# Start-up order of the first x^T tile, and the closing residual add, RMS norm and store reworked around PSUM

A Trainium2 kernel in raw Bass, reviewed for correctness before it was run.

## The reference

~~~python
import jax, jax.numpy as jnp
from jax import lax
import numpy as np
D_MODEL = 1024
BATCH = 1
SEQ = 512
DEPTH = 1
EPS = 1e-6
SGU_CHUNK = 128
SGU_GROUPS = 8
SGU_WIDTH = D_MODEL
SGU_GROUP_DIM = SGU_WIDTH // SGU_GROUPS
GLA_HEADS = 4
GLA_DK = D_MODEL // 2
GLA_DV = D_MODEL
GLA_HEAD_DK = GLA_DK // GLA_HEADS
GLA_HEAD_DV = GLA_DV // GLA_HEADS
GLA_LOWRANK = 16
GLA_GATE_NORMALIZER = 16.0
GLA_CHUNK = 64
D_FF = -(-(8 * D_MODEL) // (3 * 256)) * 256
IN_SIZES = (SGU_WIDTH, SGU_WIDTH, GLA_DK, GLA_DK, GLA_DV, GLA_DV, GLA_LOWRANK, D_MODEL, D_MODEL)
IN_COLS = 2 * SGU_WIDTH + 2 * GLA_DK + 2 * GLA_DV + GLA_LOWRANK + 2 * D_MODEL
kernel_name = "hybrid_gmlp_gla_gated_merge"
def rms_norm(x, w):
    xf = x.astype(jnp.float32)
    y = xf * lax.rsqrt(jnp.mean(xf * xf, axis=-1, keepdims=True) + EPS)
    return (y * w.astype(jnp.float32)).astype(x.dtype)
def layer_norm(x, w, b):
    xf = x.astype(jnp.float32)
    mu = jnp.mean(xf, axis=-1, keepdims=True)
    var = jnp.mean(jnp.square(xf - mu), axis=-1, keepdims=True)
    y = (xf - mu) * lax.rsqrt(var + EPS)
    return (y * w.astype(jnp.float32) + b.astype(jnp.float32)).astype(x.dtype)
def chunked_sgu(u, v, ln_w, ln_b, w_s, b_s):
    B, S, _ = v.shape
    n = S // SGU_CHUNK
    v = layer_norm(v, ln_w, ln_b)
    vc = v.reshape(B, n, SGU_CHUNK, SGU_GROUPS, SGU_GROUP_DIM)
    mask = jnp.tril(jnp.ones((SGU_CHUNK, SGU_CHUNK), dtype=bool))
    w = jnp.where(mask[None], w_s, jnp.zeros_like(w_s)).astype(v.dtype)
    mixed = jnp.einsum('gts,bnsgc->bntgc', w, vc) + b_s.T.astype(v.dtype)[:, :, None]
    return u * mixed.reshape(B, S, SGU_WIDTH)
def gla(q, k, v, gk, r, norm_w):
    out_dtype = q.dtype
    B, S, _ = q.shape
    n = S // GLA_CHUNK
    def heads(t, d):
        return t.astype(jnp.float32).reshape(B, n, GLA_CHUNK, GLA_HEADS, d).transpose(0, 3, 1, 2, 4)
    qh = heads(q, GLA_HEAD_DK) * (GLA_HEAD_DK ** -0.5)
    kh = heads(k, GLA_HEAD_DK)
    vh = heads(v, GLA_HEAD_DV)
    g = heads(gk, GLA_HEAD_DK)
    b = jnp.cumsum(g, axis=3)
    b_last = b[:, :, :, -1:, :]
    q_dec = qh * jnp.exp(b)
    k_dec = kh * jnp.exp(-b)
    k_end = kh * jnp.exp(b_last - b)
    mask = jnp.tril(jnp.ones((GLA_CHUNK, GLA_CHUNK), dtype=bool))
    scores = jnp.einsum('bhntd,bhnsd->bhnts', q_dec, k_dec)
    scores = jnp.where(mask, scores, 0.0)
    o_intra = jnp.einsum('bhnts,bhnsv->bhntv', scores, vh)
    kv = jnp.einsum('bhnsd,bhnsv->bhndv', k_end, vh)
    decay = jnp.exp(b_last[:, :, :, 0, :])
    def step(state, inp):
        dec, kv_n = inp
        return dec[..., None] * state + kv_n, state
    s0 = jnp.zeros((B, GLA_HEADS, GLA_HEAD_DK, GLA_HEAD_DV), jnp.float32)
    _, s_prev = lax.scan(step, s0, (jnp.moveaxis(decay, 2, 0), jnp.moveaxis(kv, 2, 0)))
    s_prev = jnp.moveaxis(s_prev, 0, 2)
    o = o_intra + jnp.einsum('bhntd,bhndv->bhntv', q_dec, s_prev)
    o = o * lax.rsqrt(jnp.mean(o * o, axis=-1, keepdims=True) + EPS) * norm_w.astype(jnp.float32)
    o = o.transpose(0, 2, 3, 1, 4).reshape(B, S, GLA_DV)
    return (o * jax.nn.silu(r.astype(jnp.float32))).astype(out_dtype)
def setup_inputs(seed: int = 0) -> dict:
    key = jax.random.key(seed)
    ks = jax.random.split(key, 24)
    L = DEPTH
    nrm = jax.random.normal
    def dense(k, fan_in, fan_out):
        return nrm(k, (L, fan_in, fan_out), jnp.float32) * fan_in ** -0.5
    def gain(k, d):
        return 1.0 + 0.05 * nrm(k, (L, d), jnp.float32)
    return {
        "x": nrm(ks[0], (BATCH, SEQ, D_MODEL), jnp.float32),
        "norm1_w": gain(ks[1], D_MODEL),
        "w_in": dense(ks[2], D_MODEL, IN_COLS),
        "b_in": 0.02 * nrm(ks[3], (L, IN_COLS), jnp.float32),
        "sgu_ln_w": gain(ks[4], SGU_WIDTH),
        "sgu_ln_b": 0.02 * nrm(ks[5], (L, SGU_WIDTH), jnp.float32),
        "sgu_w": 0.5 * SGU_CHUNK ** -0.5 * nrm(ks[6], (L, SGU_GROUPS, SGU_CHUNK, SGU_CHUNK), jnp.float32),
        "sgu_b": 1.0 + 0.1 * nrm(ks[7], (L, SGU_GROUPS, SGU_CHUNK), jnp.float32),
        "w_gk2": dense(ks[8], GLA_LOWRANK, GLA_DK),
        "b_gk": 0.1 * nrm(ks[9], (L, GLA_DK), jnp.float32),
        "gla_norm_w": gain(ks[10], GLA_HEAD_DV),
        "w_branch_a": dense(ks[11], SGU_WIDTH, D_MODEL),
        "w_branch_b": dense(ks[12], GLA_DV, D_MODEL),
        "w_out": dense(ks[13], D_MODEL, D_MODEL),
        "norm2_w": gain(ks[14], D_MODEL),
        "w_ffn_gate": dense(ks[15], D_MODEL, D_FF),
        "w_ffn_up": dense(ks[16], D_MODEL, D_FF),
        "w_ffn_down": dense(ks[17], D_FF, D_MODEL),
        "final_norm_w": 1.0 + 0.05 * nrm(ks[18], (D_MODEL,), jnp.float32),
    }
def reference(x, norm1_w, w_in, b_in, sgu_ln_w, sgu_ln_b, sgu_w, sgu_b, w_gk2, b_gk,
              gla_norm_w, w_branch_a, w_branch_b, w_out, norm2_w, w_ffn_gate, w_ffn_up,
              w_ffn_down, final_norm_w):
    split_points = [int(s) for s in np.cumsum(IN_SIZES)[:-1]]
    h = x
    for l in range(DEPTH):
        xn = rms_norm(h, norm1_w[l])
        proj = xn @ w_in[l] + b_in[l]
        u, v, q, k, vg, r, g_lr, gate_a, gate_b = jnp.split(proj, split_points, axis=-1)
        ya = chunked_sgu(jax.nn.gelu(u), jax.nn.gelu(v), sgu_ln_w[l], sgu_ln_b[l], sgu_w[l], sgu_b[l])
        gk = jax.nn.log_sigmoid((g_lr @ w_gk2[l] + b_gk[l]).astype(jnp.float32)) / GLA_GATE_NORMALIZER
        yb = gla(q, k, vg, gk, r, gla_norm_w[l])
        merged = jax.nn.sigmoid(gate_a) * (ya @ w_branch_a[l]) + jax.nn.sigmoid(gate_b) * (yb @ w_branch_b[l])
        h = h + merged @ w_out[l]
        xn2 = rms_norm(h, norm2_w[l])
        h = h + (jax.nn.silu(xn2 @ w_ffn_gate[l]) * (xn2 @ w_ffn_up[l])) @ w_ffn_down[l]
    return rms_norm(h, final_norm_w)
_drawn_inputs = setup_inputs
def setup_inputs(seed=0):
    import zlib
    import numpy as np
    out = dict(_drawn_inputs(seed))
    spreads = {}
    factors = {'b_in': 3.514,
     'sgu_ln_w': 8.0,
     'sgu_ln_b': 38.011,
     'b_gk': 4.032,
     'gla_norm_w': 3.379,
     'sgu_b': 2.785,
     'norm2_w': 2.834}
    for name, (base, spread) in spreads.items():
        noise = np.random.default_rng([zlib.crc32(name.encode()), seed]).standard_normal(out[name].shape)
        drawn = base * np.exp(spread * noise) if base else spread * noise
        out[name] = __import__('jax').numpy.asarray(drawn.astype(out[name].dtype))
    for name, factor in factors.items():
        out[name] = (out[name] * factor).astype(out[name].dtype)
    return out
~~~

## The kernel before

This version passed the check below.

Parts that the change does not touch are left out, as marked.

~~~python
from contextlib import ExitStack
import numpy as np
import concourse.bass as bass
from concourse import mybir
ALU = mybir.AluOpType
ACT = mybir.ActivationFunctionType
F32 = mybir.dt.float32
F32R = mybir.dt.float32r
BF16 = mybir.dt.bfloat16
U8 = mybir.dt.uint8
P = 128
SEQ = 512
D = 1024
TT = SEQ // P
KD = D // P
HEADS = 4
DK = 128
DV = 256
CHUNK = 64
NCH = SEQ // CHUNK
GROUPS = 8
LOWRANK = 16
DFF = 2816
KF = DFF // P
EPS = 1e-6
GATE_NORM = 16.0
KV_BANKS = (2, 3, 5)
BLK = 2048
HALF = 512
C_U, C_V, C_Q, C_K, C_VG, C_R, C_LR, C_GA, C_GB = 0, 1024, 2048, 2560, 3072, 4096, 5120, 5136, 6160
B_VG = 0
B_QK = 8
B_RU = 12
B_MERGE = 20
B_OUT = B_MERGE + 2
B_FFN = B_OUT + 4
FFN_IT = DFF // 256
PAIRS = FFN_IT - 1
HT = SEQ // 2
DOWN_CHUNKS = 2
DOWN_PAIRS = 2 * DOWN_CHUNKS
K_PLAIN = KD * DOWN_CHUNKS
DOWN_BLKS = KF // 2
PLAIN_BLKS = DOWN_BLKS - K_PLAIN // 2
B_DOWN = B_FFN + 2
N_BLKS = B_DOWN + PLAIN_BLKS
W_MERGE, W_OUT = 20, 36
GATE_PAIRS = 3
BRANCH_PAIRS = 4
MERGE_PAIRS = GATE_PAIRS + BRANCH_PAIRS
LAST_FFN = MERGE_PAIRS + PAIRS
LAST_PAIR = LAST_FFN + DOWN_PAIRS
SKIPPED_MERGE = 2 * MERGE_PAIRS
W_DOWN = B_DOWN + SKIPPED_MERGE + 2 * PAIRS
SKIPPED = SKIPPED_MERGE + 2 * PAIRS + 2 * DOWN_PAIRS
MERGE_LOADS = ((MERGE_PAIRS + 1) // 2 * 16, MERGE_PAIRS // 2 * 16)
N_FORMED, N_HIGH, N_LOW = 11, 12, 9
A_FORMED, A_HIGH, A_LOW, A_REFILL, A_STORED = N_FORMED + 4, N_HIGH + 4, N_LOW + 4, 6, 64
K_QK, K_LR, K_R, K_U, K_GA, K_GB, K_BGK, K_GN, K_N1, K_N2, K_END = 0, 8, 9, 17, 25, 33, 41, 45, 47, 55, 63
SUM_TILES = (20, 18, 16, 18), (18, 20, 20, 18)
SUM_ORDER = (0, 1, 2, 3), (0, 2, 1, 3)
FIRST_SUMS = 6
WARM_UP = 10
KB = 1024
BASE = 16512
def build(nc, x, x_t, wstream, w_lr, cols, vbias, lnw, lnb, sgub, sgu_wt, w_gk2, ident_d, causal_d, finalw, out):
    with ExitStack() as ctx:
        def sb(name, kb, shape, dtype=F32):
            return nc.alloc_sbuf_tensor_at(name, shape, dtype, offset=BASE + int(kb * KB))
        def sem(name):
            return ctx.enter_context(nc.semaphore(name))
# ... lines 72 to 126 left out
        SLOT = {"A11": 181, "S1": 189, "A22": 189, "S2": 197, "S4": 197, "S3": 32, "A12": 40}
# ... lines 128 to 136 left out
        def weights_of(name, c, rows):
            ks, i = slice(4 * (int(name[2]) - 1), 4 * int(name[2])), int(name[1]) - 1
            return wd[c][:, ks, i * HT:(i + 1) * HT] if rows else wp[c][:, :, ks, i * P:(i + 1) * P]
        sq_junk0 = sb("sq_junk0", 190, [P, D])
        sq_junk = sb("sq_junk", 160, [P, D])
        sq_junk2 = sb("sq_junk2", 176, [P, D])
        weighed_h = sb("weighed_h", 181, [P, 3, HALF])
        g = sb("g", 160, [P, HEADS, SEQ])
        cum = sb("cum", 168, [P, NCH, CHUNK])
        rest = sb("rest", 170, [P, NCH, CHUNK])
        expb = sb("expb", 172, [P, NCH, CHUNK])
        ah = [sb(f"ah{s}", 156 + 4 * s, [P, 2, SEQ], F32R) for s in range(2)]
        al = [sb(f"al{s}", 164 + 4 * s, [P, 2, SEQ], F32R) for s in range(2)]
# ... lines 150 to 184 left out
        down_sums = nc.dram_tensor("down_sums", (4 * DOWN_CHUNKS, P, 4 * HT), F32).ap()
        turned_sums = nc.dram_tensor("turned_sums", (4, P, 4 * HT), F32).ap()
        acc = ctx.enter_context(nc.psum_tensor("acc", [P, 8, HALF], F32))
# ... lines 188 to 194 left out
        x_landed = [sem(f"x_landed{t}") for t in range(TT)]
        xt_landed = [None] + [sem(f"xt_landed{q}") for q in range(1, 4)]
        first_half_hi, block0_low = sem("first_half_hi"), sem("block0_low")
        ffn_landed = [sem(f"ffn_landed{s}") for s in range(2)]
        quarter_landed = [sem(f"quarter_landed{hf}") for hf in range(2)]
        x0_landed = [sem(f"x0_landed{k}") for k in range(2)]
        xw_hi_ready, xw_ready = sem("xw_hi_ready"), sem("xw_ready")
        diag_ready, row_done, row_ready, xw_scaled = sem("diag_ready"), sem("row_done"), sem("row_ready"), sem("xw_scaled")
        h_landed, fw_landed, lr_landed = sem("h_landed"), sem("fw_landed"), sem("lr_landed")
        par_landed, ident_landed, gk2_landed = sem("par_landed"), sem("ident_landed"), sem("gk2_landed")
        vbias_landed, ln_landed = sem("vbias_landed"), sem("ln_landed")
        sgub_landed, swt_landed, causal_landed = sem("sgub_landed"), sem("swt_landed"), sem("causal_landed")
        eps_set, keep_set, ones_set, sct_zeroed = sem("eps_set"), sem("keep_set"), sem("ones_set"), sem("sct_zeroed")
# ... lines 208 to 242 left out
        product_done, taken, joined = sem("product_done"), sem("taken"), sem("joined")
        silp_ready, pair_ready = sem("silp_ready"), sem("pair_ready")
        first_ms_ready = sem("first_ms_ready")
        h0_low = sem("h0_low")
        sum_landed = [sem(f"sum_landed{n}") for n in range(4)]
        h_added = sem("h_added")
        vector_scaled, pool_scaled, scalar_scaled, y_stored = (
            sem("vector_scaled"), sem("pool_scaled"), sem("scalar_scaled"), sem("y_stored"))
        right_weighed, last_weighed = sem("right_weighed"), sem("last_weighed")
        block = ctx.enter_context(nc.Block())
        def act_quarters(m):
            a1, a2 = act[:, KD * m:KD * m + 4, :], act[:, KD * m + 4:KD * m + 8, :]
            return a1[:, :, 0:HT], a1[:, :, HT:SEQ], a2[:, :, 0:HT], a2[:, :, HT:SEQ]
        def loads(p):
            return MERGE_LOADS[p % 2] + 8 * PAIRS + 32 * ((p - LAST_FFN - 1) // 2 + 1)
        def wk(t, s):
            return t[s][:, :].rearrange("p (k n) -> p k n", k=KD)
        def wn(t, s):
            return t[s][:, :].rearrange("p (k n) -> p k n", k=2)
        @block.sync
        def _(sp):
            sp.dma_start(xw[:, 0, :], x_t[:, 0, :]).then_inc(x0_landed[0], 16)
            sp.dma_start(par[:, :], cols).then_inc(par_landed, 16)
            sp.dma_start(xw[:, 1, :], x_t[:, 1, :]).then_inc(x0_landed[1], 16)
            sp.dma_start(raw[0][:, D:BLK], wstream[0][:, D:BLK]).then_inc(raw_landed[0], 16)
            sp.dma_start(xw[:, 2:4, :], x_t[:, 2:4, :]).then_inc(xt_landed[1], 16)
            sp.dma_start(raw[1][:, :], wstream[1]).then_inc(raw_landed[1], 16)
            for q in range(2, 4):
                sp.dma_start(xw[:, 2 * q:2 * q + 2, :], x_t[:, 2 * q:2 * q + 2, :]).then_inc(xt_landed[q], 16)
            sp.dma_start(swt[:, :, :], sgu_wt).then_inc(swt_landed, 16)
            for t in range(2):
# ... lines 274 to 292 left out
            for n in range(4):
                dst = mt_raw[n] if n < 3 else mt4
                sp.dma_start(dst[:, :, :].rearrange("p k t -> p (k t)"), turned_sums[n]).then_inc(t_loaded, 16)
            def merge_weights(p):
                if p <= GATE_PAIRS:
# ... lines 298 to 322 left out
            W_FFN = W_OUT + 4
# ... lines 324 to 328 left out
            def sum_back(p, n):
# ... lines 330 to 333 left out
                sp.wait_ge(product_done, 7 * p + (2, 3, 4, 6)[n] - 7)
                sp.dma_start(dst, src).then_inc(sum_landed[n], 16)
            def down_weights(p):
                c, m, n = p % 2, (p - LAST_FFN - 1) // 2, (p - LAST_FFN - 1) % 2
                for hf, landed in enumerate((k1_landed[c], k2_landed[c])):
                    for j in range(2):
                        k = 4 * hf + 2 * j
                        sp.dma_start(wd[c][:, k:k + 2, :], wstream[W_DOWN + 4 * m + k // 2].rearrange("p (k n) -> p k n", k=2)
                                     [:, :, n * HALF:(n + 1) * HALF]).then_inc(landed, 16)
            for p in range(MERGE_PAIRS + 3, LAST_PAIR + 1):
                ends = p - 2 in (LAST_FFN, LAST_FFN + 2)
# ... lines 345 to 356 left out
            for s in range(2):
                sp.dma_start(raw[s][:, :], wstream[B_DOWN + SKIPPED + s]).then_inc(raw_landed[s], 16)
            sp.wait_ge(hi_ready, N_BLKS - 2)
            sp.wait_ge(lo_ready, N_BLKS - 2)
            sp.dma_start(raw[0][:, :], wstream[N_BLKS + SKIPPED - 1]).then_inc(raw_landed[0], 16)
            for t in range(TT - 1):
                sp.wait_ge(vector_scaled, t + 1 if t < 2 else 4)
                sp.wait_ge(pool_scaled, min(t + 1, 2))
                sp.dma_start(out[t * P:(t + 1) * P, :], h[:, t, :]).then_inc(y_stored, 16)
            for hf in range(2):
                if hf == 0:
                    sp.wait_ge(scalar_scaled, 1)
                else:
                    sp.wait_ge(vector_scaled, 5)
                hs = slice(hf * HALF, (hf + 1) * HALF)
                sp.dma_start(out[(TT - 1) * P:TT * P, hs], h[:, TT - 1, hs]).then_inc(y_stored, 16)
            sp.wait_ge(y_stored, 16 * (TT + 1))
        @block.gpsimd
        def _(pool):
            def low(b, s, landed):
                pool.wait_ge(raw_landed[s], landed)
                pool.wait_ge(hi_ready, b + 1)
                pool.tensor_tensor(w_lo[s][:, :], raw[s][:, :], w_hi[s][:, :], ALU.subtract).then_inc(lo_ready, 1)
            pool.wait_ge(raw_landed[0], 16)
            pool.wait_ge(hi_ready, 1)
            pool.tensor_tensor(w_lo[0][:, D:BLK], raw[0][:, D:BLK], w_hi[0][:, D:BLK], ALU.subtract).then_inc(lo_ready, 1)
            low(1, 1, 16)
            pool.wait_ge(swt_landed, 16)
# ... lines 385 to 402 left out
            def weighted(p):
# ... lines 404 to 408 left out
                for g in range(2):
                    ts = slice(4 * u + 2 * g, 4 * u + 2 * g + 2)
                    half_tiles = sg[:, ts, :].rearrange("p a (h t) -> p (a h) t", h=2)
                    pool.tensor_tensor(half_tiles, mcq[:, :, g, :], half_tiles, ALU.mult).then_inc(branch_taken, 1)
            def refill(n, y, ks, ts):
                pool.wait_ge(refill_high, n)
# ... lines 415 to 437 left out
            def gated_pair(p):
                q = (p[0], p[1] - MERGE_PAIRS)
                pool.wait_ge(silp_ready, at(q, 1))
                pool.tensor_tensor(act[:, bass.ds(at(q, 2), 2), :].rearrange("p a (h t) -> p (a h) t", h=2),
                                   silp[:, :, :], cq[:, :, 1, :], ALU.mult).then_inc(pair_ready, 1)
            def act_x(n, m, ks, ts):
                pool.wait_ge(refill_high, A_REFILL + n)
                k = KD * m + ks.start
                pool.tensor_tensor(xt_lo[:, ks, ts], act[:, k:k + 4, ts], xt_hi[:, ks, ts], ALU.subtract).then_inc(refill_low, 1)
            def act_t_low(n, m, high):
                pool.wait_ge(t_high, A_HIGH + high)
                dst, hi = (tb_lo[n][:, :, :], tb_hi[n][:, :, :]) if n < 3 else (xt_lo[:, 0:4, HT:SEQ], xt_hi[:, 0:4, HT:SEQ])
                pool.tensor_tensor(dst, sum_raw[n][:, :, :], hi, ALU.subtract).then_inc(refill_low, 1)
            def add_pair(p, halves=(0, 1)):
                pool.wait_ge(joined, 5 * p)
                pool.wait_ge(taken, 2 * p)
                n = (p - LAST_FFN - 1) % 2
                for i in halves:
                    c0 = n * HALF + i * HT
                    quarter = h[:, :, c0:c0 + HT]
                    pool.tensor_tensor(quarter, quarter, dq[(p - LAST_FFN - 1) % 2][:, 2 * i:2 * i + 2, :, :].rearrange("p j t c -> p (j t) c"),
                                       ALU.add).then_inc(h_added, 1)
            def pair(p, c, first=False):
                a12_low(c, at(p, 7, (5 if first else 4) - 7))
# ... lines 462 to 494 left out
            def low_out(s):
                pool.wait_ge(hi_ready, B_OUT + s + 1)
                pool.tensor_tensor(w_lo[s][:, :], raw_out[s][:, :], w_hi[s][:, :], ALU.subtract).then_inc(lo_ready, 1)
            pool.wait_ge(product_done, 7 * MERGE_PAIRS - 2)
            pool.wait_ge(lo_ready, B_OUT + 1)
# ... lines 500 to 503 left out
            def ffn_low(s):
                pool.wait_ge(hi_ready, B_FFN + s + 1)
                pool.tensor_tensor(w_lo[s][:, :], raw_ffn[s][:, :], w_hi[s][:, :], ALU.subtract).then_inc(lo_ready, 1)
            ffn_low(0)
            for hf in range(2):
# ... lines 509 to 525 left out
            low(B_DOWN, 0, 8 * B_DOWN)
            add_pair(LAST_PAIR - 1, (1,))
            pool.wait_ge(product_done, 7 * LAST_PAIR - 2)
            low(B_DOWN + 1, 1, 8 * B_DOWN)
            add_pair(LAST_PAIR)
            low(N_BLKS - 1, 0, 16 * (N_BLKS // 2))
            pool.wait_ge(fw_landed, 16)
            for t in range(2):
                pool.wait_ge(acc_free, 32 + 2 * t + 2)
                pool.tensor_tensor(weighed_h[:, t, :], h[:, t, HALF:D], fw[:, HALF:D], ALU.mult).then_inc(right_weighed, 1)
                pool.wait_ge(rstd_ready, 2 * TT + t + 1)
                pool.wait_ge(right_weighed, t + 1)
                pool.tensor_scalar(h[:, t, HALF:D], weighed_h[:, t, :], rstd[:, t:t + 1], None, ALU.mult).then_inc(pool_scaled, 1)
            pool.wait_ge(acc_free, 32 + 7)
            pool.tensor_tensor(weighed_h[:, 2, :], h[:, 3, 0:HALF], fw[:, 0:HALF], ALU.mult).then_inc(last_weighed, 1)
        @block.scalar
        def _(a):
            for hf in range(2):
                cs = slice(hf * HALF, (hf + 1) * HALF)
                a.dma_start(raw[0][:, cs], wstream[0][:, cs]).then_inc(quarter_landed[hf], 16)
            a.dma_start(ident[:, :], ident_d).then_inc(ident_landed, 16)
            def high(b, s, landed):
                a.wait_ge(raw_landed[s], landed)
                a.activation(w_hi[s][:, :], raw[s][:, :], ACT.Copy).then_inc(hi_ready, 1)
            def high2(b, s, used, n):
                a.wait_ge(used, n)
# ... lines 552 to 555 left out
            def stats(src, t, junk, n0):
                a.activation(junk[:, :], src, ACT.Square, accum_out=ms[:, t:t + 1]).then_inc(sq_sum, 1)
                a.wait_ge(sq_sum, n0 + t + 1)
                a.activation(sd[:, t:t + 1], ms[:, t:t + 1], ACT.Sqrt, bias=eps, scale=1.0 / D).then_inc(sd_ready, 1)
            def split_turned(t):
                for hf in range(2):
                    a.wait_ge(turned_w, 2 * t + hf + 1)
                    ks, ts = slice(4 * hf, 4 * hf + 4), slice(t * P, (t + 1) * P)
                    a.activation(xt_hi[:, ks, ts], hx[:, ks, ts], ACT.Copy).then_inc(xt_hi_ready, 1)
            def x_high(k):
                a.activation(xw_hi[:, k, :], xw[:, k, :], ACT.Copy, scale=par[:, K_N1 + k:K_N1 + k + 1]).then_inc(xw_hi_ready, 1)
            a.wait_ge(eps_set, 1)
            a.activation(warm[0], eps, ACT.Copy)
            a.wait_ge(par_landed, 16)
            a.wait_ge(x0_landed[0], 16)
            x_high(0)
            a.wait_ge(x0_landed[1], 16)
            x_high(1)
            a.wait_ge(raw_landed[0], 16)
            a.activation(w_hi[0][:, D:BLK], raw[0][:, D:BLK], ACT.Copy).then_inc(hi_ready, 1)
            a.wait_ge(xt_landed[1], 16)
            x_high(2)
# ... lines 578 to 602 left out
            for q in range(4):
                a.wait_ge(xw_scaled, 2 * q + 2)
                a.activation(xt_hi[:, 2 * q:2 * q + 2, :], xw[:, 2 * q:2 * q + 2, :], ACT.Copy).then_inc(xt_hi_ready, 1)
            a.wait_ge(lr_landed, 16)
            a.activation(lr_w[:, :, :], lr_raw[:, :, :], ACT.Copy).then_inc(lr_hi_ready, 1)
# ... lines 608 to 617 left out
            for t in range(TT):
                a.wait_ge(acc_free, 8 + 8 + 2 * t + 2)
                a.activation(vgs[:, 1, t, :], vgs[:, 1, t, :], ACT.Gelu_apprx_tanh).then_inc(vgelu_ready, 1)
            a.wait_ge(lr_done, 1)
            a.activation(glr[:, :], bank[4][:, :], ACT.Identity, bias=par[:, K_LR:K_LR + 1]).then_inc(glr_hi_ready, 1)
            def norm_root():
                a.wait_ge(bnag_ready, TT)
                a.activation(sd[:, :].unsqueeze(2), bnag[:, :, 1:2], ACT.Sqrt, bias=eps).then_inc(vsd_ready, 1)
            def queries_or_keys(i):
                for j in range(2):
                    for t in range(2):
                        n = 2 * j + t
                        a.wait_ge(tile_done, i * 4 + (n + 1))
                        a.activation(qk[:, i * 4 + n, :], bank[n][:, :], ACT.Identity,
                                     bias=par[:, i * 4 + (K_QK + n):i * 4 + (K_QK + n) + 1]).then_inc(tile_free, 1)
                    high2(i * 2 + (B_QK + 2 + j), j, tile_done, i * 4 + (2 * j + 2))
                    if i == 0 and j == 0:
                        norm_root()
            queries_or_keys(0)
            a.wait_ge(ones_set, 1)
            a.wait_ge(causal_set, 1)
            a.activation(ones_r[:, :], ones_dv[:, :], ACT.Copy).then_inc(ones_split, 1)
            for hd in range(HEADS):
                a.wait_ge(z_done, hd + 1)
                a.activation(zabs[:, hd, :], bank[4 + hd][:, :], ACT.Abs, bias=par[:, K_BGK + hd:K_BGK + hd + 1]
                             ).then_inc(zabs_ready, 1)
            a.wait_ge(zabs_ready, HEADS)
            a.activation(zabs[:, :, :], zabs[:, :, :], ACT.Exp, scale=-1.0).then_inc(zexp_ready, 1)
            a.wait_ge(zexp_ready, 1)
            a.activation(zabs[:, :, :], zabs[:, :, :], ACT.Ln, bias=1.0).then_inc(zln_ready, 1)
            queries_or_keys(1)
            a.wait_ge(t_stored, 64)
            with a.Fori(0, HEADS) as i:
                def silu_r(t):
                    a.wait_ge(tile_done, i * 4 + (8 + t + 1))
                    a.activation(yb[:, bass.ds(i * 2 + t, 1), :], bank[t][:, :].unsqueeze(1), ACT.Silu,
                                 bias=par[:, bass.ds(i * 2 + (K_R + t), 1)]).then_inc(tile_free, 1)
                silu_r(0)
                a.wait_ge(cum_ready, i + 1)
                a.activation(expb[:, :, :], cum[:, :, :], ACT.Exp, scale=1.0 / GATE_NORM).then_inc(exp_ready, 1)
                a.wait_ge(rest_ready, i + 1)
                a.activation(rest[:, :, :], rest[:, :, :], ACT.Exp, scale=1.0 / GATE_NORM).then_inc(exp_ready, 1)
# ... lines 660 to 929 left out
            def act_t(p, n):
                a.wait_ge(sum_landed[n], 16 * ((p - LAST_FFN) // 2 + 1))
                a.wait_ge(product_done, 7 * p + (2, 3, 4, 6)[n] - 7)
                dst = tb_hi[n][:, :, :] if n < 3 else xt_hi[:, 0:4, HT:SEQ]
                a.activation(dst, sum_raw[n][:, :, :], ACT.Copy).then_inc(t_high, 1)
            def down_c11(p):
                a.wait_ge(product_done, 7 * p - 2)
# ... lines 937 to 994 left out
            a.wait_ge(joined, 5 * LAST_PAIR)
            a.dma_start(fw[:, :], finalw.partition_broadcast(P)).then_inc(fw_landed, 16)
            down_high(B_DOWN + 2, 0, block_used, 9 + 1)
            act_high(2, 0)
            a.activation(warm[1], eps, ACT.Sqrt)
            for t in range(TT):
                a.wait_ge(acc_free, 32 + 2 * t + 1)
                a.activation(sq_junk2[:, 0:HALF], h[:, t, 0:HALF], ACT.Square, accum_out=ms[:, t:t + 1]).then_inc(sq_sum, 1)
                a.wait_ge(sq_sum, 2 * TT + 2 * t + 1)
                a.activation(first_ms[:, t:t + 1], ms[:, t:t + 1], ACT.Identity, bias=eps, scale=1.0 / D
                             ).then_inc(first_ms_ready, 1)
                a.wait_ge(acc_free, 32 + 2 * t + 2)
                a.activation(sq_junk2[:, HALF:D], h[:, t, HALF:D], ACT.Square, accum_out=second_sum[:, t:t + 1]).then_inc(sq_sum, 1)
                a.wait_ge(sq_sum, 2 * TT + 2 * t + 2)
                a.wait_ge(first_ms_ready, t + 1)
                a.activation(sd[:, t:t + 1], second_sum[:, t:t + 1], ACT.Sqrt, bias=first_ms[:, t:t + 1], scale=1.0 / D
                             ).then_inc(sd_ready, 1)
            a.wait_ge(last_weighed, 1)
            a.wait_ge(rstd_ready, 3 * TT)
            a.activation(h[:, 3, 0:HALF], weighed_h[:, 2, :], ACT.Copy, scale=rstd[:, 3:4]).then_inc(scalar_scaled, 1)
        @block.vector
        def _(v):
            v.memset(eps, EPS).then_inc(eps_set, 1)
            v.memset(keep[:, :], 1.0).then_inc(keep_set, 1)
            v.memset(ones_dv[:, :], 1.0 / DV).then_inc(ones_set, 1)
            v.wait_ge(keep_set, 1)
            v.memset(keep[:, :].rearrange("p (c t) -> p c t", t=CHUNK)[:, :, 0:1], 0.0).then_inc(keep_set, 1)
            for hf in range(2):
                cs = slice(hf * HALF, (hf + 1) * HALF)
                v.wait_ge(quarter_landed[hf], 16)
                v.tensor_copy(w_hi[0][:, cs], raw[0][:, cs]).then_inc(first_half_hi, 1)
            v.wait_ge(par_landed, 16)
            def weigh_turned(t):
# ... lines 1028 to 1039 left out
            def x_low(k):
                v.wait_ge(xw_hi_ready, k + 1)
                v.scalar_tensor_tensor(xw_lo[:, k, :], xw[:, k, :], par[:, K_N1 + k:K_N1 + k + 1], xw_hi[:, k, :],
                                       ALU.mult, ALU.subtract).then_inc(xw_ready, 1)
            x_low(0)
            for hf in range(2):
                cs = slice(hf * HALF, (hf + 1) * HALF)
                v.wait_ge(first_half_hi, hf + 1)
                v.tensor_tensor(w_lo[0][:, cs], raw[0][:, cs], w_hi[0][:, cs], ALU.subtract).then_inc(block0_low, 1)
            for k in range(1, KD):
                x_low(k)
            v.wait_ge(ident_landed, 16)
            for t in range(TT):
                v.wait_ge(sd_ready, t + 1)
                v.reciprocal(rstd[:, t:t + 1], sd[:, t:t + 1]).then_inc(rstd_ready, 1)
                v.wait_ge(rstd_ready, t + 1)
                v.tensor_scalar(rms_diag[:, t, :], ident[:, :], rstd[:, t:t + 1], float(DV), ALU.mult, ALU.mult
                                ).then_inc(diag_ready, 1)
            v.wait_ge(vbias_landed, 16)
            def values(i):
                for t in range(TT):
                    for hf in range(2):
                        v.wait_ge(acc_done, i * 8 + (2 * t + hf + 1))
                        cs = slice(hf * HALF, (hf + 1) * HALF)
                        v.scalar_tensor_tensor(vgs[:, i, t, cs], bank[2 * t + hf][:, :], rstd[:, t:t + 1],
                                               vbias_bc[:, i, cs], ALU.mult, ALU.add).then_inc(acc_free, 1)
            values(0)
            v.wait_ge(row_ready, 1)
            for k in range(KD):
                v.scalar_tensor_tensor(xw[:, k, :], xw[:, k, :], par[:, K_N1 + k:K_N1 + k + 1], rms_row[:, :],
                                       ALU.mult, ALU.mult).then_inc(xw_scaled, 1)
            for q in range(4):
                ks = slice(2 * q, 2 * q + 2)
                v.wait_ge(xt_hi_ready, q + 1)
                v.tensor_tensor(xt_lo[:, ks, :], xw[:, ks, :], xt_hi[:, ks, :], ALU.subtract).then_inc(xt_ready, 1)
            v.wait_ge(lr_hi_ready, 1)
            c3, c2 = slice(96, 96 + LOWRANK), slice(64, 64 + LOWRANK)
# ... lines 1077 to 1099 left out
            v.scalar_tensor_tensor(glr[c1, :], bank[4][c1, :], par[c1, K_LR:K_LR + 1], glr[c1, :],
                                   ALU.add, ALU.subtract).then_inc(glr_ready, 1)
            for t in range(TT):
                v.wait_ge(vgelu_ready, t + 1)
# ... lines 1104 to 1518 left out
            def down_quarter(p, n, b, u):
                v.tensor_tensor(dq[(p - LAST_FFN - 1) % 2][:, n, :, :], bank[b][:, :].rearrange("p (g t) -> p g t", g=2),
                                u[:, :].rearrange("p (g t) -> p g t", g=2), ALU.add).then_inc(joined, 1)
            def down_c21(p):
                v.wait_ge(product_done, 7 * p - 1)
# ... lines 1524 to 1572 left out
            for p in range(LAST_FFN + 1, LAST_PAIR + 1):
                down_pair(p)
            down_c12(LAST_PAIR)
            act_low(2, 0)
            v.wait_ge(fw_landed, 16)
            v.wait_ge(h_added, 2 * DOWN_PAIRS)
            def add_half(t, hf):
                v.wait_ge(acc_done, 24 + 2 * t + hf + 1)
                hs = h[:, t, hf * HALF:(hf + 1) * HALF]
                v.tensor_tensor(hs, bank[2 * t + hf][:, :], hs, ALU.add).then_inc(acc_free, 1)
            def root(t):
                v.wait_ge(sd_ready, 2 * TT + t + 1)
                v.reciprocal(rstd[:, t:t + 1], sd[:, t:t + 1]).then_inc(rstd_ready, 1)
            def scale_half(t, hf):
                v.wait_ge(rstd_ready, 2 * TT + t + 1)
                hs = slice(hf * HALF, (hf + 1) * HALF)
                v.scalar_tensor_tensor(h[:, t, hs], h[:, t, hs], rstd[:, t:t + 1], fw[:, hs], ALU.mult, ALU.mult
                                       ).then_inc(vector_scaled, 1)
            add_half(0, 0)
            add_half(0, 1)
            for t in range(2):
                add_half(t + 1, 0)
                root(t)
                scale_half(t, 0)
                add_half(t + 1, 1)
            add_half(3, 0)
            root(2)
            add_half(3, 1)
            scale_half(2, 0)
            scale_half(2, 1)
            root(3)
            scale_half(3, 1)
        @block.tensor
        def _(pe):
            def turn(src, dst0, t):
                for hf in range(2):
                    pe.wait_ge(norm_ready, 2 * t + hf + 1)
                    for k in range(4):
                        c = (4 * hf + k) * P
                        last = pe.transpose(bank[dst0 + hf][:, k * P:(k + 1) * P], src[:, c:c + P], ident[:, :])
                    last.then_inc(turned, 1)
            def arrived(b):
                pe.wait_ge(hi_ready, b + 1)
                pe.wait_ge(lo_ready, b + 1)
            def tile_T(dst, wh, wl, t, rh, rl, ts=slice(0, SEQ), ks=range(KD)):
                cs = slice(t * P, (t + 1) * P)
                for k in ks:
                    pe.matmul(dst, wh[:, k, cs], rh[:, k, ts], start=(k == 0), stop=False)
                    pe.matmul(dst, wh[:, k, cs], rl[:, k, ts], start=False, stop=False)
                    last = pe.matmul(dst, wl[:, k, cs], rh[:, k, ts], start=False, stop=(k == KD - 1))
                return last
            def block_N(s, lh, ll, first, last, before=None, between=None, order=range(TT)):
                wh, wl = wn(w_hi, s), wn(w_lo, s)
                for t in order:
                    if before is not None:
                        before(t)
                    for hf in range(2):
                        cs = slice(hf * HALF, (hf + 1) * HALF)
                        for k in range(2):
                            ts = slice(t * P, (t + 1) * P)
                            dst = bank[2 * t + hf][:, :]
                            pe.matmul(dst, lh[:, k, ts], wh[:, k, cs], start=(first and k == 0), stop=False)
                            pe.matmul(dst, lh[:, k, ts], wl[:, k, cs], start=False, stop=False)
                            mm = pe.matmul(dst, ll[:, k, ts], wh[:, k, cs], start=False, stop=(last and k == 1))
                        if last:
                            mm.then_inc(acc_done, 1)
                        if between is not None and hf == 0:
                            between(t)
                if not last:
                    mm.then_inc(block_used, 1)
            pe.sem_inc(acc_free, 8)
            pe.wait_ge(ones_set, 1)
            with pe.Fori(0, WARM_UP):
                pe.matmul(bank[7][:, 0:P], ones_dv[:, :], ones_dv[:, :], start=True, stop=True)
            pe.wait_ge(xw_hi_ready, 1)
            def first_products(c, k, lh, w):
                for hf in range(2):
                    cs = slice(hf * HALF, (hf + 1) * HALF)
                    if c == 0 and k == 0 and lh is xw_hi:
                        pe.wait_ge(first_half_hi if w is w_hi else block0_low, hf + 1)
                    for t in range(TT):
                        mm = pe.matmul(bank[2 * t + hf][:, :], lh[:, 2 * c + k, t * P:(t + 1) * P], wn(w, c)[:, k, cs],
                                       start=(c == 0 and k == 0 and lh is xw_hi and w is w_hi), stop=False)
                return mm
            first_products(0, 0, xw_hi, w_hi)
            pe.wait_ge(xw_ready, 1)
            first_products(0, 0, xw_lo, w_hi)
            first_products(0, 0, xw_hi, w_lo)
            pe.wait_ge(xw_hi_ready, 2)
            pe.wait_ge(hi_ready, 1)
            first_products(0, 1, xw_hi, w_hi)
            pe.wait_ge(xw_ready, 2)
            first_products(0, 1, xw_lo, w_hi)
            pe.wait_ge(lo_ready, 1)
            first_products(0, 1, xw_hi, w_lo).then_inc(block_used, 1)
            pe.wait_ge(xw_hi_ready, 4)
            pe.wait_ge(hi_ready, 2)
            for k in range(2):
# ... lines 1671 to 1675 left out
            for k in range(2):
                mm = first_products(1, k, xw_hi, w_lo)
            mm.then_inc(block_used, 1)
            for b in range(2, B_QK):
                i, j = b // 4, b % 4
# ... lines 1681 to 1683 left out
                if b == 4:
                    pe.wait_ge(diag_ready, TT)
                    pe.wait_ge(acc_free, 8 + 1)
                    for t in range(TT):
                        mm = pe.matmul(bank[0][:, t * P:(t + 1) * P], ones_dv[:, :], rms_diag[:, t, :], start=True, stop=True)
                    mm.then_inc(row_done, 1)
                def free(t):
                    if b == 4:
                        pe.wait_ge(acc_free, 8 + 2 * t + 2)
                        if t == 0:
                            pe.wait_ge(row_ready, 1)
# ... lines 1695 to 1699 left out
            pe.wait_ge(ident_landed, 16)
            pe.wait_ge(acc_free, 8 + 8 + 5)
            for k in range(KD):
                pe.matmul(bank[4][:, :], lr_w[:, k, :], xt_hi[:, k, :], start=(k == 0), stop=False)
                mm = pe.matmul(bank[4][:, :], lr_w[:, k, :], xt_lo[:, k, :], start=False, stop=(k == KD - 1))
            mm.then_inc(lr_done, 1)
            def queries_or_keys(i):
                for j in range(2):
                    arrived(i * 2 + (B_QK + j))
                    for t in range(2):
                        n = 2 * j + t
                        pe.wait_ge(tile_free, i * 4 + (n + 1))
                        tile_T(bank[n][:, :], wk(w_hi, j), wk(w_lo, j), t, xt_hi, xt_lo).then_inc(tile_done, 1)
            pe.wait_ge(acc_free, 8 + 16)
            pe.sem_inc(tile_free, 4)
            queries_or_keys(0)
# ... lines 1716 to 1720 left out
            queries_or_keys(1)
            pe.wait_ge(ones_set, 1)
            pe.wait_ge(swt_masked, 1)
            pe.wait_ge(ones_split, 1)
            for i in range(HEADS):
                def gate_tile(j, t):
                    n = 2 * j + t
                    pe.wait_ge(tile_free, i * 4 + (8 + n + 3))
                    tile_T(bank[t][:, :], wk(w_hi, j), wk(w_lo, j), t, xt_hi, xt_lo).then_inc(tile_done, 1)
                def mix(q):
                    w = swt[:, bass.ds(i * 2 + q, 1), :].rearrange("p a t -> p (a t)")
                    for n in range(TT):
                        mm = pe.matmul(bank[4 - q][:, n * P:(n + 1) * P], vns[:, n, q * P:(q + 1) * P], w,
                                       start=True, stop=True)
                    mm.then_inc(mixed_done, 1)
                if i == 0:
                    arrived(B_RU)
# ... lines 1738 to 1964 left out
            def down_product(name, x, b, start):
                wh, wl = row_hi[name], row_lo[name]
                for t in range(2):
                    dst = bank[b][:, t * HT:(t + 1) * HT]
                    ts = slice(t * P, (t + 1) * P)
                    for k in range(4):
# ... lines 1971 to 1973 left out
                        mm = pe.matmul(dst, x[1][:, k, ts], wh[:, k, :], start=False, stop=(k == 3),
                                       skip_group_check=True)
                mm.then_inc(product_done, 1)
            def down_pair(p):
                m = (p - LAST_FFN - 1) // 2
# ... lines 1979 to 2009 left out
                pe.wait_ge(joined, 5 * p - 2)
                if renewed:
                    pe.wait_ge(refill_low, A_REFILL + 5 * m + 5)
                down_product("S4", x22, 2, False)
            for p in range(LAST_FFN + 1, LAST_PAIR + 1):
                down_pair(p)
            def down(m, s, first=False, last=False):
                arrived(m + B_DOWN)
                pe.wait_ge(al_ready, m + 1)
                def free(t):
                    if first and t == 0:
                        pe.wait_ge(taken, 2 * LAST_PAIR)
                    if first and t == 1:
                        pe.wait_ge(joined, 5 * LAST_PAIR)
                block_N(s, ah[s], al[s], first, last, free)
            down(0, 0, first=True)
            down(PLAIN_BLKS - 2, 1)
            down(PLAIN_BLKS - 1, 0, last=True)
def _t_block(w, c0):
    return w[:, c0:c0 + 256].reshape(KD, P, 256).transpose(1, 0, 2).reshape(P, BLK)
def _n_block(w, j, c0=0):
    return w[256 * j:256 * (j + 1), c0:c0 + D].reshape(2, P, D).transpose(1, 0, 2).reshape(P, BLK)
def _tiles(v):
# ... lines 2033 to 2042 left out
def kernel(x, norm1_w, w_in, b_in, sgu_ln_w, sgu_ln_b, sgu_w, sgu_b, w_gk2, b_gk, gla_norm_w,
# ... lines 2044 to 2084 left out
    aps = {k: nc.dram_tensor(k, a.shape, mybir.dt.from_np(a.dtype), kind="ExternalInput").ap() for k, a in arrays.items()}
    aps["out"] = nc.dram_tensor("out", (SEQ, D), F32, kind="ExternalOutput").ap()
# ... lines 2087 to 2090 left out
~~~

## The change

The opening is shortened by loading and splitting the first x^T tile in two halves, so that TensorE can begin on the first two token tiles before the rest arrives, with fewer warm-up matmuls and the ones memset moved to the front. At the end, the residual `h` is added into the PSUM banks between the second and third plain down-projection blocks, and the last block then accumulates on top of it. ScalarE takes its sums of squares and VectorE its scaled outputs straight from PSUM. This removes the adds after the last matmul and the GpSimd share of the final scaling.

~~~diff
--- before.py
+++ after.py
@@ -59,9 +59,9 @@
 K_QK, K_LR, K_R, K_U, K_GA, K_GB, K_BGK, K_GN, K_N1, K_N2, K_END = 0, 8, 9, 17, 25, 33, 41, 45, 47, 55, 63
 SUM_TILES = (20, 18, 16, 18), (18, 20, 20, 18)
 SUM_ORDER = (0, 1, 2, 3), (0, 2, 1, 3)
 FIRST_SUMS = 6
-WARM_UP = 10
+WARM_UP = 8
 KB = 1024
 BASE = 16512
 def build(nc, x, x_t, wstream, w_lr, cols, vbias, lnw, lnb, sgub, sgu_wt, w_gk2, ident_d, causal_d, finalw, out):
     with ExitStack() as ctx:
@@ -139,9 +139,9 @@
             return wd[c][:, ks, i * HT:(i + 1) * HT] if rows else wp[c][:, :, ks, i * P:(i + 1) * P]
         sq_junk0 = sb("sq_junk0", 190, [P, D])
         sq_junk = sb("sq_junk", 160, [P, D])
         sq_junk2 = sb("sq_junk2", 176, [P, D])
-        weighed_h = sb("weighed_h", 181, [P, 3, HALF])
+        weighed_h = sb("weighed_h", 181, [P, HALF])
         g = sb("g", 160, [P, HEADS, SEQ])
         cum = sb("cum", 168, [P, NCH, CHUNK])
         rest = sb("rest", 170, [P, NCH, CHUNK])
         expb = sb("expb", 172, [P, NCH, CHUNK])
@@ -197,8 +197,9 @@
         first_half_hi, block0_low = sem("first_half_hi"), sem("block0_low")
         ffn_landed = [sem(f"ffn_landed{s}") for s in range(2)]
         quarter_landed = [sem(f"quarter_landed{hf}") for hf in range(2)]
         x0_landed = [sem(f"x0_landed{k}") for k in range(2)]
+        x00_landed, x00_high = sem("x00_landed"), sem("x00_high")
         xw_hi_ready, xw_ready = sem("xw_hi_ready"), sem("xw_ready")
         diag_ready, row_done, row_ready, xw_scaled = sem("diag_ready"), sem("row_done"), sem("row_ready"), sem("xw_scaled")
         h_landed, fw_landed, lr_landed = sem("h_landed"), sem("fw_landed"), sem("lr_landed")
         par_landed, ident_landed, gk2_landed = sem("par_landed"), sem("ident_landed"), sem("gk2_landed")
@@ -245,11 +246,10 @@
         first_ms_ready = sem("first_ms_ready")
         h0_low = sem("h0_low")
         sum_landed = [sem(f"sum_landed{n}") for n in range(4)]
         h_added = sem("h_added")
-        vector_scaled, pool_scaled, scalar_scaled, y_stored = (
-            sem("vector_scaled"), sem("pool_scaled"), sem("scalar_scaled"), sem("y_stored"))
-        right_weighed, last_weighed = sem("right_weighed"), sem("last_weighed")
+        vector_scaled, scalar_scaled, y_stored = sem("vector_scaled"), sem("scalar_scaled"), sem("y_stored")
+        tile_paused, residual_in, last_weighed = sem("tile_paused"), sem("residual_in"), sem("last_weighed")
         block = ctx.enter_context(nc.Block())
         def act_quarters(m):
             a1, a2 = act[:, KD * m:KD * m + 4, :], act[:, KD * m + 4:KD * m + 8, :]
             return a1[:, :, 0:HT], a1[:, :, HT:SEQ], a2[:, :, 0:HT], a2[:, :, HT:SEQ]
@@ -260,10 +260,11 @@
         def wn(t, s):
             return t[s][:, :].rearrange("p (k n) -> p k n", k=2)
         @block.sync
         def _(sp):
-            sp.dma_start(xw[:, 0, :], x_t[:, 0, :]).then_inc(x0_landed[0], 16)
             sp.dma_start(par[:, :], cols).then_inc(par_landed, 16)
+            sp.dma_start(xw[:, 0, 0:HT], x_t[:, 0, 0:HT]).then_inc(x00_landed, 16)
+            sp.dma_start(xw[:, 0, HT:SEQ], x_t[:, 0, HT:SEQ]).then_inc(x0_landed[0], 16)
             sp.dma_start(xw[:, 1, :], x_t[:, 1, :]).then_inc(x0_landed[1], 16)
             sp.dma_start(raw[0][:, D:BLK], wstream[0][:, D:BLK]).then_inc(raw_landed[0], 16)
             sp.dma_start(xw[:, 2:4, :], x_t[:, 2:4, :]).then_inc(xt_landed[1], 16)
             sp.dma_start(raw[1][:, :], wstream[1]).then_inc(raw_landed[1], 16)
@@ -359,16 +360,15 @@
             sp.wait_ge(hi_ready, N_BLKS - 2)
             sp.wait_ge(lo_ready, N_BLKS - 2)
             sp.dma_start(raw[0][:, :], wstream[N_BLKS + SKIPPED - 1]).then_inc(raw_landed[0], 16)
             for t in range(TT - 1):
-                sp.wait_ge(vector_scaled, t + 1 if t < 2 else 4)
-                sp.wait_ge(pool_scaled, min(t + 1, 2))
+                sp.wait_ge(vector_scaled, 2 * t + 2)
                 sp.dma_start(out[t * P:(t + 1) * P, :], h[:, t, :]).then_inc(y_stored, 16)
             for hf in range(2):
                 if hf == 0:
                     sp.wait_ge(scalar_scaled, 1)
                 else:
-                    sp.wait_ge(vector_scaled, 5)
+                    sp.wait_ge(vector_scaled, 2 * TT - 1)
                 hs = slice(hf * HALF, (hf + 1) * HALF)
                 sp.dma_start(out[(TT - 1) * P:TT * P, hs], h[:, TT - 1, hs]).then_inc(y_stored, 16)
             sp.wait_ge(y_stored, 16 * (TT + 1))
         @block.gpsimd
@@ -528,17 +528,8 @@
             pool.wait_ge(product_done, 7 * LAST_PAIR - 2)
             low(B_DOWN + 1, 1, 8 * B_DOWN)
             add_pair(LAST_PAIR)
             low(N_BLKS - 1, 0, 16 * (N_BLKS // 2))
-            pool.wait_ge(fw_landed, 16)
-            for t in range(2):
-                pool.wait_ge(acc_free, 32 + 2 * t + 2)
-                pool.tensor_tensor(weighed_h[:, t, :], h[:, t, HALF:D], fw[:, HALF:D], ALU.mult).then_inc(right_weighed, 1)
-                pool.wait_ge(rstd_ready, 2 * TT + t + 1)
-                pool.wait_ge(right_weighed, t + 1)
-                pool.tensor_scalar(h[:, t, HALF:D], weighed_h[:, t, :], rstd[:, t:t + 1], None, ALU.mult).then_inc(pool_scaled, 1)
-            pool.wait_ge(acc_free, 32 + 7)
-            pool.tensor_tensor(weighed_h[:, 2, :], h[:, 3, 0:HALF], fw[:, 0:HALF], ALU.mult).then_inc(last_weighed, 1)
         @block.scalar
         def _(a):
             for hf in range(2):
                 cs = slice(hf * HALF, (hf + 1) * HALF)
@@ -566,10 +557,13 @@
                 a.activation(xw_hi[:, k, :], xw[:, k, :], ACT.Copy, scale=par[:, K_N1 + k:K_N1 + k + 1]).then_inc(xw_hi_ready, 1)
             a.wait_ge(eps_set, 1)
             a.activation(warm[0], eps, ACT.Copy)
             a.wait_ge(par_landed, 16)
+            w0 = par[:, K_N1:K_N1 + 1]
+            a.wait_ge(x00_landed, 16)
+            a.activation(xw_hi[:, 0, 0:HT], xw[:, 0, 0:HT], ACT.Copy, scale=w0).then_inc(x00_high, 1)
             a.wait_ge(x0_landed[0], 16)
-            x_high(0)
+            a.activation(xw_hi[:, 0, HT:SEQ], xw[:, 0, HT:SEQ], ACT.Copy, scale=w0).then_inc(xw_hi_ready, 1)
             a.wait_ge(x0_landed[1], 16)
             x_high(1)
             a.wait_ge(raw_landed[0], 16)
             a.activation(w_hi[0][:, D:BLK], raw[0][:, D:BLK], ACT.Copy).then_inc(hi_ready, 1)
@@ -997,27 +991,27 @@
             down_high(B_DOWN + 2, 0, block_used, 9 + 1)
             act_high(2, 0)
             a.activation(warm[1], eps, ACT.Sqrt)
             for t in range(TT):
-                a.wait_ge(acc_free, 32 + 2 * t + 1)
-                a.activation(sq_junk2[:, 0:HALF], h[:, t, 0:HALF], ACT.Square, accum_out=ms[:, t:t + 1]).then_inc(sq_sum, 1)
+                a.wait_ge(acc_done, 24 + 2 * t + 1)
+                a.activation(sq_junk2[:, 0:HALF], bank[2 * t][:, :], ACT.Square, accum_out=ms[:, t:t + 1]).then_inc(sq_sum, 1)
                 a.wait_ge(sq_sum, 2 * TT + 2 * t + 1)
                 a.activation(first_ms[:, t:t + 1], ms[:, t:t + 1], ACT.Identity, bias=eps, scale=1.0 / D
                              ).then_inc(first_ms_ready, 1)
-                a.wait_ge(acc_free, 32 + 2 * t + 2)
-                a.activation(sq_junk2[:, HALF:D], h[:, t, HALF:D], ACT.Square, accum_out=second_sum[:, t:t + 1]).then_inc(sq_sum, 1)
+                a.wait_ge(acc_done, 24 + 2 * t + 2)
+                a.activation(sq_junk2[:, HALF:D], bank[2 * t + 1][:, :], ACT.Square, accum_out=second_sum[:, t:t + 1]).then_inc(sq_sum, 1)
                 a.wait_ge(sq_sum, 2 * TT + 2 * t + 2)
                 a.wait_ge(first_ms_ready, t + 1)
                 a.activation(sd[:, t:t + 1], second_sum[:, t:t + 1], ACT.Sqrt, bias=first_ms[:, t:t + 1], scale=1.0 / D
                              ).then_inc(sd_ready, 1)
             a.wait_ge(last_weighed, 1)
             a.wait_ge(rstd_ready, 3 * TT)
-            a.activation(h[:, 3, 0:HALF], weighed_h[:, 2, :], ACT.Copy, scale=rstd[:, 3:4]).then_inc(scalar_scaled, 1)
+            a.activation(h[:, 3, 0:HALF], weighed_h[:, :], ACT.Copy, scale=rstd[:, 3:4]).then_inc(scalar_scaled, 1)
         @block.vector
         def _(v):
+            v.memset(ones_dv[:, :], 1.0 / DV).then_inc(ones_set, 1)
             v.memset(eps, EPS).then_inc(eps_set, 1)
             v.memset(keep[:, :], 1.0).then_inc(keep_set, 1)
-            v.memset(ones_dv[:, :], 1.0 / DV).then_inc(ones_set, 1)
             v.wait_ge(keep_set, 1)
             v.memset(keep[:, :].rearrange("p (c t) -> p c t", t=CHUNK)[:, :, 0:1], 0.0).then_inc(keep_set, 1)
             for hf in range(2):
                 cs = slice(hf * HALF, (hf + 1) * HALF)
@@ -1575,34 +1569,31 @@
             down_c12(LAST_PAIR)
             act_low(2, 0)
             v.wait_ge(fw_landed, 16)
             v.wait_ge(h_added, 2 * DOWN_PAIRS)
-            def add_half(t, hf):
-                v.wait_ge(acc_done, 24 + 2 * t + hf + 1)
-                hs = h[:, t, hf * HALF:(hf + 1) * HALF]
-                v.tensor_tensor(hs, bank[2 * t + hf][:, :], hs, ALU.add).then_inc(acc_free, 1)
+            for t in range(TT):
+                v.wait_ge(tile_paused, t + 1)
+                for hf in range(2):
+                    b = bank[2 * t + hf][:, :]
+                    v.tensor_tensor(b, b, h[:, t, hf * HALF:(hf + 1) * HALF], ALU.add).then_inc(residual_in, 1)
             def root(t):
                 v.wait_ge(sd_ready, 2 * TT + t + 1)
                 v.reciprocal(rstd[:, t:t + 1], sd[:, t:t + 1]).then_inc(rstd_ready, 1)
+                v.wait_ge(rstd_ready, 2 * TT + t + 1)
             def scale_half(t, hf):
-                v.wait_ge(rstd_ready, 2 * TT + t + 1)
                 hs = slice(hf * HALF, (hf + 1) * HALF)
-                v.scalar_tensor_tensor(h[:, t, hs], h[:, t, hs], rstd[:, t:t + 1], fw[:, hs], ALU.mult, ALU.mult
+                v.scalar_tensor_tensor(h[:, t, hs], bank[2 * t + hf][:, :], rstd[:, t:t + 1], fw[:, hs], ALU.mult, ALU.mult
                                        ).then_inc(vector_scaled, 1)
-            add_half(0, 0)
-            add_half(0, 1)
-            for t in range(2):
-                add_half(t + 1, 0)
+            v.wait_ge(residual_in, 2 * TT)
+            for t in range(TT - 1):
                 root(t)
                 scale_half(t, 0)
-                add_half(t + 1, 1)
-            add_half(3, 0)
-            root(2)
-            add_half(3, 1)
-            scale_half(2, 0)
-            scale_half(2, 1)
-            root(3)
-            scale_half(3, 1)
+                if t == TT - 2:
+                    v.wait_ge(sq_sum, 4 * TT - 1)
+                    v.tensor_tensor(weighed_h[:, :], bank[6][:, :], fw[:, 0:HALF], ALU.mult).then_inc(last_weighed, 1)
+                scale_half(t, 1)
+            root(TT - 1)
+            scale_half(TT - 1, 1)
         @block.tensor
         def _(pe):
             def turn(src, dst0, t):
                 for hf in range(2):
@@ -1620,9 +1611,9 @@
                     pe.matmul(dst, wh[:, k, cs], rh[:, k, ts], start=(k == 0), stop=False)
                     pe.matmul(dst, wh[:, k, cs], rl[:, k, ts], start=False, stop=False)
                     last = pe.matmul(dst, wl[:, k, cs], rh[:, k, ts], start=False, stop=(k == KD - 1))
                 return last
-            def block_N(s, lh, ll, first, last, before=None, between=None, order=range(TT)):
+            def block_N(s, lh, ll, first, last, before=None, between=None, order=range(TT), pause=False, resumed=False):
                 wh, wl = wn(w_hi, s), wn(w_lo, s)
                 for t in order:
                     if before is not None:
                         before(t)
@@ -1630,28 +1621,33 @@
                         cs = slice(hf * HALF, (hf + 1) * HALF)
                         for k in range(2):
                             ts = slice(t * P, (t + 1) * P)
                             dst = bank[2 * t + hf][:, :]
-                            pe.matmul(dst, lh[:, k, ts], wh[:, k, cs], start=(first and k == 0), stop=False)
-                            pe.matmul(dst, lh[:, k, ts], wl[:, k, cs], start=False, stop=False)
-                            mm = pe.matmul(dst, ll[:, k, ts], wh[:, k, cs], start=False, stop=(last and k == 1))
+                            pe.matmul(dst, lh[:, k, ts], wh[:, k, cs], start=(first and k == 0), stop=False, skip_group_check=resumed)
+                            pe.matmul(dst, lh[:, k, ts], wl[:, k, cs], start=False, stop=False, skip_group_check=resumed)
+                            mm = pe.matmul(dst, ll[:, k, ts], wh[:, k, cs], start=False, stop=((last or pause) and k == 1),
+                                           skip_group_check=resumed)
                         if last:
                             mm.then_inc(acc_done, 1)
                         if between is not None and hf == 0:
                             between(t)
-                if not last:
+                    if pause:
+                        mm.then_inc(tile_paused, 1)
+                if not last and not pause:
                     mm.then_inc(block_used, 1)
             pe.sem_inc(acc_free, 8)
             pe.wait_ge(ones_set, 1)
             with pe.Fori(0, WARM_UP):
                 pe.matmul(bank[7][:, 0:P], ones_dv[:, :], ones_dv[:, :], start=True, stop=True)
-            pe.wait_ge(xw_hi_ready, 1)
+            pe.wait_ge(x00_high, 1)
             def first_products(c, k, lh, w):
                 for hf in range(2):
                     cs = slice(hf * HALF, (hf + 1) * HALF)
                     if c == 0 and k == 0 and lh is xw_hi:
                         pe.wait_ge(first_half_hi if w is w_hi else block0_low, hf + 1)
                     for t in range(TT):
+                        if c == 0 and k == 0 and lh is xw_hi and w is w_hi and hf == 0 and t == TT // 2:
+                            pe.wait_ge(xw_hi_ready, 1)
                         mm = pe.matmul(bank[2 * t + hf][:, :], lh[:, 2 * c + k, t * P:(t + 1) * P], wn(w, c)[:, k, cs],
                                        start=(c == 0 and k == 0 and lh is xw_hi and w is w_hi), stop=False)
                 return mm
             first_products(0, 0, xw_hi, w_hi)
@@ -2012,19 +2008,21 @@
                     pe.wait_ge(refill_low, A_REFILL + 5 * m + 5)
                 down_product("S4", x22, 2, False)
             for p in range(LAST_FFN + 1, LAST_PAIR + 1):
                 down_pair(p)
-            def down(m, s, first=False, last=False):
+            def down(m, s, first=False, last=False, pause=False):
                 arrived(m + B_DOWN)
                 pe.wait_ge(al_ready, m + 1)
                 def free(t):
                     if first and t == 0:
                         pe.wait_ge(taken, 2 * LAST_PAIR)
                     if first and t == 1:
                         pe.wait_ge(joined, 5 * LAST_PAIR)
-                block_N(s, ah[s], al[s], first, last, free)
+                    if last:
+                        pe.wait_ge(residual_in, 2 * t + 2)
+                block_N(s, ah[s], al[s], first, last, free, pause=pause, resumed=last)
             down(0, 0, first=True)
-            down(PLAIN_BLKS - 2, 1)
+            down(PLAIN_BLKS - 2, 1, pause=True)
             down(PLAIN_BLKS - 1, 0, last=True)
 def _t_block(w, c0):
     return w[:, c0:c0 + 256].reshape(KD, P, 256).transpose(1, 0, 2).reshape(P, BLK)
 def _n_block(w, j, c0=0):
~~~

## The check

The check is the build for the chip, then a run in the instruction-level simulator with its race detector on. The run must end, and the outputs must be finite and agree with the reference within bounds. The ways it can end:

A. it passes
B. a data race: two accesses to the same memory (SBUF, PSUM or DRAM) that nothing orders, a PSUM bank conflict among them
C. a semaphore race: a wait that different increments can meet, or an increment or clear that is not ordered with a wait and can change what the wait sees
D. deadlock or hang: instructions wait on each other for ever, whether the build finds the cycle, the simulator stops, or the run times out
E. NaN or inf turns up in an output or on the way
F. wrong values: finite, but they differ from the reference by more than the check allows
G. a read of memory that was never written or still holds another tile's data, or an access out of bounds
H. the build refuses the kernel: no space, an operand or instruction that the hardware rules do not allow, or a check of the builder such as low-precision accumulation
I. the chip stops the program with an error

## The review, before the run

**Adding the residual inside an accumulation group (most risk).** `PLAIN_BLKS` is 11 - 8 = 3, so the calls are `down(0, 0, first=True)`, `down(1, 1, pause=True)` and `down(2, 0, last=True)`.

- The first block sets the written bits of all eight banks. The pause block closes each group with `stop=((last or pause) and k == 1)`.
- VectorE then runs `v.tensor_tensor(b, b, h[...], ALU.add)`. The Trainium skill's PSUM page says that VectorE writes neither set nor clear these bits. The bits are still set, so the last block with `start=False` adds to the seeded value.
- The nonzero seed is safe only because earlier matmuls wrote every column of these banks, and they did.
- `skip_group_check=resumed` covers reopening a closed group. `down_product` already uses this flag, and `S4` already passes start as False.

**Bank ownership.**

- PE to VectorE: `mm.then_inc(tile_paused, 1)` sits on the last matmul of tile t, after both halves. VectorE waits `tile_paused, t + 1` and touches banks 2t and 2t+1 while PE is on other banks.
- VectorE back to PE: `pe.wait_ge(residual_in, 2 * t + 2)` matches two increments per tile in order.
- PE to ScalarE: waits on `acc_done` 24+2t+1 and 24+2t+2 use the base of 24 that the old `add_half` used. PE is then on another bank.
- ScalarE to VectorE: `root(t)` waits `sd_ready`, which follows both squares of tile t. Bank 6 is read early, behind `sq_sum >= 4 * TT - 1` = 15. The base is 8 and tile 3's first square is the 15th, so ScalarE can only be on bank 7.

**Counts.**

- `vector_scaled` goes (0,0) 1, (0,1) 2, (1,0) 3, (1,1) 4, (2,0) 5, (2,1) 6, (3,1) 7. SP waits 2, 4, 6, then 7.
- `rstd_ready` ends at 12, as ScalarE waits.
- `acc_free` no longer passes 32, and every visible wait above 32 has been removed.
- `block_used` loses the increment of `down(1)`. It stands at 9 before the down blocks and 10 after `down(0)`; the only visible late wait is `block_used, 9 + 1`. No third block uses slot 1.

**Deadlock.** The last block now depends on `fw_landed`, `h_added` 8 and VectorE.

- GpSimd does `add_pair(LAST_PAIR)` before the last `low`, and nothing there needs PE's last block.
- VectorE does `act_low(2, 0)` before it waits on `tile_paused`. Of PE's down blocks, that needs only `block_used` 10, from `down(0)`.
- ScalarE's loop over tiles does not wait on VectorE's scaling. No cycle exists.

**Buffers.**

- `h` is overwritten only after `residual_in` 8, so every residual read is over. ScalarE's write of tile 3 follows `last_weighed`.
- `weighed_h` shrinks to 2 KB at the same offset. VectorE writes it after `sq_sum` 15, hence after PE's use of the A11 slot.
- `sq_junk2` is written after `acc_done` 25. PE reached that only past `residual_in` 2, so the same earlier work is ordered as before.

**Operands.** Each VectorE instruction has one PSUM tensor input, the PSUM output is fp32, and shapes are [128, 512].

**Start-up.**

- PE waits `x00_high` for tiles 0 and 1. At `t == TT // 2` in the first half it waits `xw_hi_ready, 1`; columns 0..255 and 256..511 match these tiles exactly.
- `par` is waited for before its use as scale.
- Both x DMAs reach VectorE through ScalarE's two waits before the second activation.
- Fewer warm-up passes and reordered memsets change only timing. The memsets keep their own semaphores.

**Least trust.** `x_low(0)` reads all of `xw_hi[:, 0, :]` but waits only `xw_hi_ready, 1`. That increment is on the second half's activation; the first half increments `x00_high`, which VectorE never waits for. This is safe because ScalarE is a strict FIFO, so the second completion follows the first. It would count as a race only in a detector that ignores completion order within an engine. The PE code already relies on that order, with one increment on the last matmul of a series.

**Smaller doubts.** Two more semaphores net are allocated, and the full list is not shown.

Chances: A 88%, B 4%, C 1%, D 1%, E 0.5%, F 2.5%, G 0.5%, H 2%, I 0.5%.

Forecast: A

## The result

The version passed the check. It also gave the right result on a Trainium2 chip.

## Which parts matter

Each of these was run through the same check:

- the change without its part at lines 1006 to 1604 (from `a.wait_ge(acc_free, 32 + 2 * t + 2)`) of the kernel before: was refused by the build ("IndexError: too many indices for AP: access pattern is 2-dimensional, but 3 were indexed /   line 2088, in kernel: build(nc, **aps) /   line 532, in build: @block.scalar")

## Why

**The seeded bank.** The riskiest step is VectorE writing a nonzero residual into banks that TensorE then adds to.
- `PLAIN_BLKS` is 11 - 8 = 3. Of the three plain blocks, only `down(0, 0, first=True)` issues `start=True`, once at k == 0 in each of the eight banks, and its matmuls cover all 512 columns and 128 partitions.
- The bits are therefore set before `v.tensor_tensor(b, b, h[...], ALU.add)` runs. By the Trainium skill's PSUM page, that write leaves the bits alone, and a later matmul without the first flag adds wherever a bit is set.
- The last block runs with `first` false, so it adds to the sum plus the residual.
- A start flag in the last block would have overwritten both the residual and the first two blocks. Adding the residual before `down(0)` would have lost it in the same way. Both are reasoned from the page and not run.

**The handover of each bank pair.** In TensorE's order, `down(1)` for tile t ends with `mm.then_inc(tile_paused, 1)` on the tile's last matmul, after both halves.
- VectorE waits `tile_paused, t + 1` and then makes two increments of `residual_in`.
- TensorE's `free(t)` in the last block waits `residual_in, 2 * t + 2`, which is both increments for that tile. Waiting for `2 * t + 1` would have left the odd bank open to a collision or a lost sum (not run).

**No cycle.** TensorE's order is `down(0)`, `down(1)`, then the wait on `residual_in`. VectorE's order is `act_low(2, 0)`, then the waits on `fw_landed` and `h_added`, then `tile_paused`. The release for slot 0 comes from `down(0)`, as ScalarE's `block_used, 9 + 1` indicates; the body of `act_low` is not printed. `down(1)` gives `tile_paused` with no wait on `residual_in`.

**Reading the finished sums.** ScalarE waits `acc_done` at 24 + 2t + 1 and 24 + 2t + 2, one per bank.
- VectorE's scaling follows `sd_ready`, which comes after both squares of that tile, so the two readers of a bank are apart.
- Bank 6 is the exception, because VectorE reads it before tile 3's root. The wait is `sq_sum` at 4 * 4 - 1 = 15, and the first square of tile 3 is number 8 + 6 + 1 = 15. A wait for 14 would have allowed ScalarE and VectorE on bank 6 together, or a read before its last matmul (not run).

**The retired counters.** The final adds no longer increment `acc_free`, so every wait above 32 had to go with them. The visible ones, on ScalarE and GpSimd, are gone. `vector_scaled` reaches 2, 4 and 6 after tiles 0 to 2, then 7, which are exactly the values SP waits for.

**The split start-up tile.** TensorE reads columns 0 to 255 after `x00_high` and the rest after `xw_hi_ready, 1`. `x_low(0)` reads the whole tile on `xw_hi_ready, 1` alone, which relies on ScalarE finishing its two activations in order. The race detector accepted it.

**The part left out.** It removed the rewrite that starts in ScalarE's final loop, and the build stopped with "too many indices for AP: access pattern is 2-dimensional, but 3 were indexed". This fits the old `weighed_h[:, 2, :]` meeting the new two-dimensional `weighed_h`. It shows that the shape and its users must change together, and nothing about the orderings. No run removed a single wait, so the necessity of each one is argued from code. Waits inside the lines left out cannot be checked here.

## On a chip

A simulator pass leaves open whether silicon keeps the written bits through a VectorE write and whether any two engines meet in one PSUM bank at real timing in a way the race detector did not see; the Trainium skill's PSUM page describes both effects as measured on trn2. Here the chip run gave the right result, so in that run the bits held and no collision showed in the output.

## The review in hindsight

The forecast was right. The deciding step was "The bits are still set, so the last block with `start=False` adds to the seeded value", together with the handover counts for `tile_paused` and `residual_in`. The bank 6 arithmetic (base 8, fifteenth square) was also worked out rather than assumed.

The place given least trust, `x_low(0)` on `xw_hi_ready, 1`, rests on in-order completion on ScalarE, and the detector raised nothing there. The comparison with PE's single increment on the last matmul of a series was a fair analogy, not a proof for ScalarE.

One real looseness stands under "Deadlock": `act_low(2, 0)` "needs only `block_used` 10" is stated as fact. The body of that function is not printed, and the number is inferred from ScalarE's `down_high(B_DOWN + 2, 0, block_used, 9 + 1)`. The result agrees with it.

## What to carry to other kernels

When another engine adds a nonzero value to a PSUM bank in mid-accumulation, check that matmuls have already set the bits of every column, in every 32-partition quadrant used, with or since the last start flag there, and that no matmul between the add and the final read carries a start flag on that bank. Then check the handover in both directions, bank by bank, with counts. When a counter loses its last increments or a buffer loses a dimension, find every user of the old form; here a partial change was refused by the build over the index.
